# A change to a kernel

A Trainium2 kernel in Tile. Each change is traced through the code before it is run; then its result is given, and at the end why.

## The inputs

From the reference program:

~~~python
D_MODEL = 2048
BATCH = 1
SEQ = 1024
DEPTH = 1
N_MIXERS = 3
EXPAND = 2
D_INNER = EXPAND * D_MODEL
CHUNK = 128
A_GROUPS = 8
A_GROUP_DIM = D_INNER // A_GROUPS
B_GROUPS = 8
B_GROUP_DIM = D_INNER // B_GROUPS
POOL_WINDOWS = (2, 4, 8, 16)
C_GROUPS = len(POOL_WINDOWS)
C_GROUP_DIM = D_INNER // C_GROUPS
EPS = 1e-6
kernel_name = "hybrid_gmlp_fnet_pool_encoder"
_drawn_inputs = setup_inputs
def setup_inputs(seed: int = 0) -> dict:
    key = jax.random.key(seed)
    ks = jax.random.split(key, 20)
    na, nb, nc = _layers_of_kind(0), _layers_of_kind(1), _layers_of_kind(2)
    f32 = jnp.float32
    nrm = lambda k, shape, s: jax.random.normal(k, shape, f32) * s
    din = D_MODEL ** -0.5
    dout = D_INNER ** -0.5
    return {
        "x": jax.random.normal(ks[0], (BATCH, SEQ, D_MODEL), f32),
        "a_norm": 1.0 + nrm(ks[1], (na, D_MODEL), 0.05),
        "a_w_in": nrm(ks[2], (na, D_MODEL, 3 * D_INNER), din),
        "a_v_gain": 1.0 + nrm(ks[3], (na, D_INNER), 0.05),
        "a_w_s": nrm(ks[4], (na, A_GROUPS, CHUNK, CHUNK), 0.5 * CHUNK ** -0.5),
        "a_b_s": 1.0 + nrm(ks[5], (na, A_GROUPS, CHUNK), 0.1),
        "a_w_out": nrm(ks[6], (na, D_INNER, D_MODEL), dout),
        "b_norm": 1.0 + nrm(ks[7], (nb, D_MODEL), 0.05),
        "b_w_in": nrm(ks[8], (nb, D_MODEL, 2 * D_INNER), din),
        "b_w_mix": nrm(ks[9], (nb, B_GROUPS, B_GROUP_DIM, B_GROUP_DIM), B_GROUP_DIM ** -0.5),
        "b_w_out": nrm(ks[10], (nb, D_INNER, D_MODEL), dout),
        "c_norm": 1.0 + nrm(ks[11], (nc, D_MODEL), 0.05),
        "c_w_in": nrm(ks[12], (nc, D_MODEL, 2 * D_INNER), din),
        "c_w_mix": nrm(ks[13], (nc, C_GROUPS, C_GROUP_DIM, C_GROUP_DIM), C_GROUP_DIM ** -0.5),
        "c_scale": 1.0 + nrm(ks[14], (nc, D_INNER), 0.1),
        "c_w_out": nrm(ks[15], (nc, D_INNER, D_MODEL), dout),
        "final_norm": 1.0 + nrm(ks[16], (D_MODEL,), 0.05),
    }
def setup_inputs(seed=0):
    import zlib
    import numpy as np
    out = dict(_drawn_inputs(seed))
    spreads = {}
    factors = {'a_v_gain': 6.355}
    for name, (base, spread) in spreads.items():
        noise = np.random.default_rng([zlib.crc32(name.encode()), seed]).standard_normal(out[name].shape)
        drawn = base * np.exp(spread * noise) if base else spread * noise
        out[name] = __import__('jax').numpy.asarray(drawn.astype(out[name].dtype))
    for name, factor in factors.items():
        out[name] = (out[name] * factor).astype(out[name].dtype)
    return out
~~~

## The kernel

This version passes the check below.

~~~python
from contextlib import ExitStack
import concourse.bass as bass
import concourse.tile as tile
from concourse import mybir
from concourse._compat import with_exitstack
F32 = mybir.dt.float32
F32R = mybir.dt.float32r
AF = mybir.ActivationFunctionType
ALU = mybir.AluOpType
PSUM = bass.MemoryType.PSUM
DRAM = bass.MemoryType.DRAM
P = 128
EPS = 1e-6
A_OF = {1: (11, 1, 22), 2: (21, 1, 22), 3: (11,), 4: (22,), 5: (11, 1, 12), 6: (21, -1, 11), 7: (12, -1, 22)}
B_OF = {1: (11, 1, 22), 2: (11,), 3: (12, -1, 22), 4: (21, -1, 11), 5: (22,), 6: (11, 1, 12), 7: (21, 1, 22)}
IN_ORDER = (1, 2, 5, 4, 3, 7, 6)
OUT_ORDER = (3, 5, 2, 4, 1, 7, 6)
TO_C = {1: ((11, 1), (22, 1)), 2: ((21, 1), (22, -1)), 3: ((12, 1), (22, 1)), 4: ((11, 1), (21, 1)),
        5: ((12, 1), (11, -1)), 6: ((22, 1),), 7: ((11, 1),)}
DONE_AFTER = {3: (), 5: (12,), 2: (), 4: (21,), 1: (), 7: (11,), 6: (22,)}
@with_exitstack
def gmlp_kernel(ctx, tc, x, xT, g_in, w_in, gain, wsT, bsT, w_out, fnorm, out):
    nc = tc.nc
    S, D = x.shape
    E = w_out.shape[0]
    NCH = S // P
    HCH = NCH // 2
    HT = S // 2
    G = wsT.shape[0]
    C = E // G
    CB = C // P
    JI = D // P // 4
    JO = E // P // 4
    NV = G // 2
    AHEAD, LOADS = 2, 3
    main = ctx.enter_context(tc.tile_pool(name="main", bufs=1))
    ps = ctx.enter_context(tc.tile_pool(name="ps", bufs=1, space=PSUM))
    dram = ctx.enter_context(tc.tile_pool(name="dram", bufs=1, space=DRAM))
    SLOTS = {"big": 25, "hl": 6, "sum": 3, "ax": 16}
    def slot(tag, name, dt=F32):
        return main.tile([P, 2, C], dt, tag=tag, name=name, bufs=SLOTS[tag])
    def bank_set(n, name):
        return [ps.tile([P, 2, 512], F32, tag=f"set{n}_{t}", name=f"{name}_{t}") for t in range(2)]
    def const(shape, name):
        return main.tile(shape, F32, tag=name, name=name)
    g_sb = const([P, D // P], "g_sb")
    nc.gpsimd.dma_start(out=g_sb, in_=g_in)
    bs_sb = const([P, G], "bs_sb")
    nc.gpsimd.dma_start(out=bs_sb, in_=bsT)
    mhalf = const([P, NCH], "mhalf")
    nc.gpsimd.memset(mhalf, -0.5)
    ws_sb = const([P, G, P], "ws_sb")
    nc.gpsimd.dma_start(out=ws_sb, in_=wsT.rearrange("g q p -> q g p"))
    rv = const([P, NCH], "rv")
    ssv = const([P, NCH, G], "ssv")
    ssv_t = const([P, NCH], "ssv_t")
    def inv_rms(ss, width, r):
        m = main.tile([P, ss.shape[1]], F32, tag="m_inv", name="m_inv", bufs=2)
        nc.vector.tensor_scalar(out=m, in0=ss, scalar1=1.0 / width, scalar2=EPS, op0=ALU.mult, op1=ALU.add)
        nc.gpsimd.tensor_tensor(out=r, in0=m, in1=mhalf[:, : ss.shape[1]], op=ALU.pow)
    def split(raw, hi, lo):
        nc.scalar.activation(out=hi, in_=raw, func=AF.Copy)
        nc.vector.tensor_tensor(out=lo, in0=raw, in1=hi.bitcast(F32), op=ALU.subtract)
    def mm3(acc, ah, al, bh, bl, start, stop, on=False):
        nc.tensor.matmul(out=acc, lhsT=ah, rhs=bh, start=start, stop=False, skip_group_check=on)
        nc.tensor.matmul(out=acc, lhsT=ah, rhs=bl, start=False, stop=False, skip_group_check=on)
        nc.tensor.matmul(out=acc, lhsT=al, rhs=bh, start=False, stop=stop, skip_group_check=on)
    def combine(of, load, tag, name):
        if len(of) == 1:
            return load(of[0])
        a, b = load(of[0]), load(of[2])
        s = slot("sum", name)
        nc.vector.tensor_tensor(out=s, in0=a, in1=b, op=ALU.add if of[1] > 0 else ALU.subtract)
        return s
    strips = [((E + 2 * i * C), (E + (2 * i + 1) * C)) for i in range(NV)]
    strips += [(g * C, 2 * E + g * C) for g in range(G)]
    outs = [(0, C), (2 * C, 3 * C)]
    steps = [("in", s, p, j) for s in range(len(strips)) for p in IN_ORDER for j in range(JI)]
    n_in = len(steps)
    steps += [("out", s, p, j) for p in OUT_ORDER for s in range(len(outs)) for j in range(JO)]
    v_dram = [[dram.tile([P, HCH, C], F32, tag=f"v{g}_{h}", name=f"v{g}_{h}") for h in range(2)] for g in range(G)]
    y_dram = [[dram.tile([P, CB, HT], F32, tag=f"y{g}_{h}", name=f"y{g}_{h}") for h in range(2)] for g in range(G)]
    a_dram = {(p, j): [dram.tile([P, 2, HT], F32, tag=f"a{p}_{j}{l}", name=f"a{p}_{j}{l}") for l in "hl"]
              for p in IN_ORDER for j in range(JI)}
    wraw, yraw, wparts, aparts = {}, {}, {}, {}
    hx = {}
    def load_w(step, block):
        kind, s, p, j = step
        mat, cols, n = (w_in, strips, JI) if kind == "in" else (w_out, outs, JO)
        cached = kind == "in" and s > 0
        key = (kind, s, 0 if cached else p, block, j)
        if key not in wraw:
            k = ((block // 10 - 1) * n + j) * 2 * P
            col = cols[s][block % 10 - 1]
            wraw[key] = slot("big", "w_raw")
            nc.sync.dma_start(
                out=wraw[key], in_=mat[k:k + 2 * P, col:col + C].rearrange("(u p) c -> p u c", p=P))
        return wraw[key]
    def load_y(step, block):
        _, _, p, j = step
        key = (p, block, j)
        if key not in yraw:
            g, b = divmod(((block % 10 - 1) * JO + j) * 2, CB)
            yraw[key] = slot("big", "y_raw")
            nc.gpsimd.dma_start(out=yraw[key], in_=y_dram[g][block // 10 - 1][:, b:b + 2, :])
        return yraw[key]
    def prefetch(i):
        if i >= len(steps):
            return
        kind, s, p, j = step = steps[i]
        for block in B_OF[p][::2]:
            load_w(step, block)
        if kind == "in" and s > 0:
            parts = [slot("big", f"a_{l}", F32R) for l in ("hi", "lo")]
            for t, d in zip(parts, a_dram[p, j]):
                nc.sync.dma_start(out=t.bitcast(F32), in_=d)
            aparts[i] = parts
        if kind == "out" and s == 0:
            for block in A_OF[p][::2]:
                load_y(step, block)
    normal = set()
    def h_block(step, block):
        key = ((block % 10 - 1) * JI + step[3], block // 10 - 1)
        t = hx[key]
        if key not in normal:
            normal.add(key)
            for u in range(2):
                k = key[0] * 2 + u
                nc.vector.scalar_tensor_tensor(
                    out=t[:, u], in0=t[:, u], scalar=g_sb[:, k:k + 1], in1=r_b[:, key[1]],
                    op0=ALU.mult, op1=ALU.mult)
        return t
    def feed(i):
        if i >= len(steps):
            return
        kind, s, p, j = step = steps[i]
        first = kind == "in" and s == 0
        if first or (kind == "out" and s == 0):
            load = h_block if first else load_y
            raw = combine(A_OF[p], lambda b: load(step, b), "sum", "a_sum")
            parts = [slot("ax", f"a_{l}", F32R) for l in ("hi", "lo")]
            split(raw, *parts)
            aparts[i] = parts
            if first:
                for t, d in zip(parts, a_dram[p, j]):
                    nc.gpsimd.dma_start(out=d, in_=t.bitcast(F32))
        elif kind == "out":
            aparts[i] = aparts[i - JO]
        raw = combine(B_OF[p], lambda b: load_w(step, b), "sum", "w_sum")
        wparts[i] = [slot("hl", f"w_{l}", F32R) for l in ("hi", "lo")]
        split(raw, *wparts[i])
    todo = []
    def work(n):
        for _ in range(min(n, len(todo))):
            todo.pop(0)()
    ones = slot("sum", "ones")
    nc.vector.memset(ones[:, 0, :P], 1.0)
    ss_x = bank_set(0, "ss_x")[0]
    order_x = [(jj, h) for j in range(JI) for jj in (j, JI + j) for h in range(2)]
    for n, (jj, h) in enumerate(order_x):
        t = hx[jj, h] = slot("big", "x_t")
        nc.sync.dma_start(
            out=t, in_=xT[jj * 2 * P:(jj + 1) * 2 * P, h * HT:(h + 1) * HT].rearrange("(u p) c -> p u c", p=P))
        sq = slot("ax", "sq_x")
        nc.scalar.activation(out=sq, in_=t, func=AF.Square)
        for u in range(2):
            nc.tensor.matmul(out=ss_x[:, h], lhsT=ones[:, 0, :P], rhs=sq[:, u], start=n < 2 and u == 0,
                             stop=n >= len(order_x) - 2 and u == 1)
    for i in range(LOADS):
        prefetch(i)
    m_x, r_b, t_x = slot("ax", "m_x"), slot("sum", "r_b"), slot("ax", "t_x")
    nc.vector.tensor_scalar(out=m_x, in0=ss_x, scalar1=1.0 / D, scalar2=EPS, op0=ALU.mult, op1=ALU.add)
    nc.scalar.activation(out=t_x, in_=m_x, func=AF.Sqrt)
    nc.vector.reciprocal(out=r_b, in_=t_x)
    nc.vector.tensor_tensor(out=t_x, in0=r_b, in1=r_b, op=ALU.mult)
    nc.vector.scalar_tensor_tensor(out=t_x, in0=t_x, scalar=-0.5, in1=m_x, op0=ALU.mult, op1=ALU.mult)
    nc.vector.scalar_tensor_tensor(out=r_b, in0=t_x, scalar=1.5, in1=r_b, op0=ALU.add, op1=ALU.mult)
    def finish_v(g, half, t, v, gains):
        sq = slot("ax", "sq_v")
        for c in range(2):
            n = half * HCH + 2 * t + c
            nc.scalar.activation(out=sq[:, c], in_=v[:, c], func=AF.Square, accum_out=ssv[:, n, g:g + 1])
            nc.vector.tensor_tensor(out=v[:, c], in0=v[:, c], in1=gains[:, g % 2], op=ALU.mult)
        nc.gpsimd.dma_start(out=v_dram[g][half][:, 2 * t:2 * t + 2], in_=v)
    def finish_rv():
        nc.vector.tensor_reduce(out=ssv_t, in_=ssv, axis=mybir.AxisListType.X, op=ALU.add)
        inv_rms(ssv_t, E, rv)
    Q = 32
    spatial = {}
    def prepare_spatial(g, c):
        vr = slot("ax", "v_raw")
        h, t = divmod(c, 2)
        nc.gpsimd.dma_start(out=vr, in_=v_dram[g][h][:, 2 * t:2 * t + 2])
        vp = [slot("ax", f"v_{l}", F32R) for l in ("hi", "lo")]
        split(vr, *vp)
        if c % 2 == 0:
            spatial["w"] = slot("ax", "ws_hl", F32R).rearrange("p a (l b) -> p a l b", l=4)
        ws = spatial["w"]
        for u in range(2):
            n = 2 * c + u
            at = 2 * (c % 2) + u
            wh, wl = ws[:, 0, at], ws[:, 1, at]
            nc.scalar.activation(out=wh, in_=ws_sb[:, g], func=AF.Copy, scale=rv[:, n:n + 1])
            nc.vector.scalar_tensor_tensor(
                out=wl, in0=ws_sb[:, g], scalar=rv[:, n:n + 1], in1=wh.bitcast(F32),
                op0=ALU.mult, op1=ALU.subtract)
            spatial[n] = wh, wl, vp[0][:, u], vp[1][:, u]
    def apply_spatial(g, n_set, prod):
        for half in range(2):
            banks = bank_set(n_set, f"sv{g}_{half}")
            for m in range(HCH):
                sv = banks[m // 2][:, m % 2]
                wh, wl, vh, vl = spatial[half * HCH + m]
                mm3(sv, wh, wl, vh, vl, True, True)
                y = prod[half][m // 2][:, m % 2]
                nc.vector.scalar_tensor_tensor(
                    out=y, in0=sv, scalar=bs_sb[:, g:g + 1], in1=y, op0=ALU.add, op1=ALU.mult)
            for t in range(2):
                todo.append(lambda half=half, t=t: finish_y(g, half, t, prod[half][t], 0))
                todo.append(lambda half=half, t=t: finish_y(g, half, t, prod[half][t], 1))
    yts = {}
    def finish_y(g, half, t, y, c):
        if c == 0:
            yts[0] = slot("ax", "y_t").rearrange("p a (b c) -> p (a b) c", c=2 * P)
        yt = yts[0]
        yv = y[:, c].rearrange("t (b q c) -> t b q c", b=CB, q=P // Q)
        for i in range(P // Q):
            for q in range(P // Q):
                nc.vector.transpose(
                    out=yt[q * Q:(q + 1) * Q, :, c * P + i * Q:c * P + (i + 1) * Q],
                    in_=yv[i * Q:(i + 1) * Q, :, q, :])
        if c == 1:
            nc.gpsimd.dma_start(out=y_dram[g][half][:, :, 2 * t * P:2 * (t + 1) * P], in_=yt)
    def products(i, banks, fresh):
        _, _, p, j = steps[i]
        (ah, al), (bh, bl) = aparts[i], wparts[i]
        last = j == (JI if i < n_in else JO) - 1
        for u in range(2):
            for m in range(HCH):
                t = slice(m * P, (m + 1) * P)
                mm3(banks[m // 2][:, m % 2], ah[:, u, t], al[:, u, t], bh[:, u], bl[:, u],
                    fresh and j == 0 and u == 0, last and u == 1, not fresh)
    def advance(i):
        prefetch(i + LOADS)
        feed(i + AHEAD)
    for i in range(AHEAD):
        feed(i)
    i = 0
    pending = None
    for s in range(len(strips)):
        is_v = s < NV
        g = s - NV
        a, b = s % 2, (s + 1) % 2
        sets, cs, gains = {}, {}, None
        if is_v:
            gains = slot("ax", "gain_b")
            nc.gpsimd.dma_start(
                out=gains.rearrange("p a b -> p (a b)"),
                in_=gain[:, 2 * s * C:2 * (s + 1) * C].broadcast_to([P, 2 * C]))
        def act(block, t, src, s=s, g=g, is_v=is_v, cs=cs, gains=gains):
            half, n = block // 10 - 1, block % 10 - 1
            d = cs[block][t]
            nc.scalar.activation(out=d, in_=src, func=AF.Gelu_apprx_tanh if is_v or n == 0 else AF.Silu)
            if is_v:
                todo.append(lambda: finish_v(2 * s + n, half, t, d, gains))
            elif block in (11, 22):
                u = cs[10 * (half + 1) + 1][t]
                gt = cs[10 * (half + 1) + 2][t]
                todo.append(lambda: nc.vector.tensor_tensor(out=u, in0=u, in1=gt, op=ALU.mult))
        def end_of(p, banks, cs=cs, act=act):
            for t in range(2):
                if p == 1:
                    if t == 0:
                        cs[22] = [slot("ax", f"u{t}") for t in range(2)]
                    todo.append(lambda t=t: nc.scalar.activation(out=cs[22][t], in_=banks[t], func=AF.Copy))
                elif p in (2, 5):
                    todo.append(lambda t=t: nc.vector.tensor_tensor(
                        out=cs[22][t], in0=cs[22][t], in1=banks[t], op=ALU.subtract))
                elif p in (4, 3):
                    block = 21 if p == 4 else 12
                    if t == 0:
                        cs[block] = [slot("ax", f"c{block}_{t}") for t in range(2)]
                    todo.append(lambda t=t, block=block: act(block, t, banks[t]))
                else:
                    block = 11 if p == 7 else 22
                    if t == 0 and p == 7:
                        cs[11] = [slot("ax", f"c11_{t}") for t in range(2)]
                    def last(t=t, block=block):
                        nc.vector.tensor_tensor(out=cs[block][t], in0=cs[22][t], in1=banks[t], op=ALU.add)
                        act(block, t, cs[block][t])
                    todo.append(last)
        for p in IN_ORDER:
            fresh = p in (1, 2, 5)
            if fresh:
                sets[p] = bank_set(b if p == 2 else a, f"m{p}")
            chain = sets[{4: 2, 7: 2, 3: 5, 6: 5}.get(p, p)]
            if p == 2 and pending is not None:
                apply_spatial(*pending)
                pending = None
            for j in range(JI):
                advance(i)
                products(i, chain, fresh)
                if p == 1 and s > NV:
                    prepare_spatial(g - 1, j)
                work(3)
                i += 1
            end_of(p, chain)
            if p == 2 and s == NV:
                todo.append(finish_rv)
        if not is_v:
            pending = g, a ^ 1 if s + 1 == len(strips) else a, [[cs[11][t] for t in range(2)], [cs[21][t] for t in range(2)]]
    NB = D // C
    sso = [main.tile([P, HCH, NB], F32, tag=f"sso{h}", name=f"sso{h}") for h in range(2)]
    acc = {}
    fn_b = []
    finished = []
    def init_acc(s, block):
        if (s, block) in acc:
            return
        acc[s, block] = [slot("big", f"o{block}_{t}") for t in range(2)]
        col = outs[s][block % 10 - 1]
        for t in range(2):
            r0 = ((block // 10 - 1) * HCH + 2 * t) * P
            nc.gpsimd.dma_start(
                out=acc[s, block][t], in_=x[r0:r0 + 2 * P, col:col + C].rearrange("(u p) c -> p u c", p=P))
    def add_to(s, p, t, banks):
        for block, sign in TO_C[p]:
            d = acc[s, block][t]
            nc.vector.tensor_tensor(out=d, in0=d, in1=banks[t], op=ALU.add if sign > 0 else ALU.subtract)
    def squares(s, block, t):
        n = outs[s][block % 10 - 1] // C
        h = block // 10 - 1
        sq = slot("sum", "sq_o")
        for c in range(2):
            nc.scalar.activation(out=sq[:, c], in_=acc[s, block][t][:, c], func=AF.Square,
                                 accum_out=sso[h][:, 2 * t + c, n:n + 1])
    def times_fn(s, block, t):
        n = outs[s][block % 10 - 1] // C
        for c in range(2):
            d = acc[s, block][t][:, c]
            nc.vector.tensor_tensor(out=d, in0=d, in1=fn_b[n // 2][:, n % 2], op=ALU.mult)
    def finish_rows(h, m):
        ss = main.tile([P, 1], F32, tag="ss", name="ss", bufs=4)
        ro = main.tile([P, 1], F32, tag="ro", name="ro", bufs=4)
        nc.vector.tensor_reduce(out=ss, in_=sso[h][:, m], axis=mybir.AxisListType.X, op=ALU.add)
        inv_rms(ss, D, ro)
        r0 = (h * HCH + m) * P
        for s in range(2):
            for n in range(2):
                block = 10 * (h + 1) + n + 1
                d = acc[s, block][m // 2][:, m % 2]
                if n == 0:
                    nc.vector.tensor_scalar(out=d, in0=d, scalar1=ro, scalar2=None, op0=ALU.mult)
                else:
                    nc.scalar.activation(out=d, in_=d, func=AF.Copy, scale=ro)
                col = outs[s][n]
                nc.sync.dma_start(out=out[r0:r0 + P, col:col + C], in_=d)
    n_set = a ^ 1
    if pending is not None:
        work(len(todo))
        for c in range(HCH):
            prepare_spatial(G - 1, c)
        apply_spatial(pending[0], n_set, pending[2])
        pending = None
    for p in OUT_ORDER:
        for s in range(len(outs)):
            n_set ^= 1
            banks = bank_set(n_set, f"o{p}_{s}")
            last = p == OUT_ORDER[-1] and s == 1
            for j in range(JO):
                if j == JO // 2:
                    for block, _ in TO_C[p]:
                        init_acc(s, block)
                    if p == OUT_ORDER[-1] and s == 0:
                        for n in range(2):
                            fn_b.append(slot("ax", f"fn_b{n}"))
                            nc.gpsimd.dma_start(
                                out=fn_b[n].rearrange("p a b -> p (a b)"),
                                in_=fnorm[:, 2 * n * C:2 * (n + 1) * C].broadcast_to([P, 2 * C]))
                        for s_, block in finished:
                            for t in range(2):
                                todo.append(lambda s_=s_, block=block, t=t: times_fn(s_, block, t))
                        for m in range(HCH):
                            todo.append(lambda m=m: finish_rows(0, m))
                advance(i)
                products(i, banks, True)
                work(2)
                i += 1
            for t in range(2):
                todo.append(lambda p=p, s=s, t=t, banks=banks: add_to(s, p, t, banks))
            for block in DONE_AFTER[p]:
                finished.append((s, block))
                for t in range(2):
                    todo.append(lambda s=s, block=block, t=t: squares(s, block, t))
                    if p == OUT_ORDER[-1]:
                        todo.append(lambda s=s, block=block, t=t: times_fn(s, block, t))
    work(len(todo))
    for m in range(HCH):
        finish_rows(1, m)
def kernel(**inputs):
    import numpy as _np
    import concourse.bacc as _bacc
    import concourse.tile as _tile
    from concourse import mybir as _mybir
    from concourse.bass_utils import run_bass_kernel_spmd as _run
    x = _np.asarray(inputs["x"])[0]
    d = x.shape[1]
    laid = {
        "x": x,
        "xT": x.T,
        "g_in": _np.asarray(inputs["a_norm"])[0].reshape(d // P, P).T,
        "w_in": _np.asarray(inputs["a_w_in"])[0],
        "gain": _np.asarray(inputs["a_v_gain"]),
        "wsT": _np.asarray(inputs["a_w_s"])[0].transpose(0, 2, 1),
        "bsT": _np.asarray(inputs["a_b_s"])[0].T,
        "w_out": _np.asarray(inputs["a_w_out"])[0],
        "fnorm": _np.asarray(inputs["final_norm"]).reshape(1, d),
    }
    nc = _bacc.Bacc("TRN2", target_bir_lowering=False, num_devices=1)
    arrays, args = {}, []
    for name, a in laid.items():
        a = _np.ascontiguousarray(a)
        arrays[f"in_{name}"] = a
        args.append(nc.dram_tensor(f"in_{name}", a.shape, _mybir.dt.from_np(a.dtype), kind="ExternalInput").ap())
    args.append(nc.dram_tensor("out", x.shape, _mybir.dt.float32, kind="ExternalOutput").ap())
    with _tile.TileContext(nc) as tc:
        gmlp_kernel(tc, *args)
    r = _run(nc, [arrays], core_ids=[0])
    return r.results[0]["out"].reshape(inputs["x"].shape)
~~~

## The check

Each version is built for the chip and then run in the instruction-level simulator with its race detector on. The run must end, and the outputs must be finite and agree with the reference within bounds. A version can fail by a data race, a semaphore race, a deadlock, NaN or inf, wrong values, a read of memory that it has not written, or a refusal by the build. The simulator fills memory that was never written with NaN and refuses most reads of bytes that still belong to an earlier tile. Tile gives a tile its slot at its first write; tiles of one tag take their slots in the order in which the code first writes them, while other ready work may be reordered; a deadlock over slots is found when the kernel is built.

## Change 1, to the kernel above

~~~diff
--- before.py
+++ after.py
@@ -101,6 +101,8 @@
         key = (p, block, j)
         if key not in yraw:
             g, b = divmod(((block % 10 - 1) * JO + j) * 2, CB)
+            if g == G - 1 and pairs_of_y[0] < 4 * G:
+                work_all()
             yraw[key] = slot("big", "y_raw")
             nc.gpsimd.dma_start(out=yraw[key], in_=y_dram[g][block // 10 - 1][:, b:b + 2, :])
         return yraw[key]
@@ -119,17 +121,32 @@
             for block in A_OF[p][::2]:
                 load_y(step, block)
     normal = set()
-    def h_block(step, block):
+    def h_block(step, block, us=(0, 1)):
         key = ((block % 10 - 1) * JI + step[3], block // 10 - 1)
         t = hx[key]
-        if key not in normal:
-            normal.add(key)
-            for u in range(2):
+        for u in us:
+            if key + (u,) not in normal:
+                normal.add(key + (u,))
                 k = key[0] * 2 + u
                 nc.vector.scalar_tensor_tensor(
                     out=t[:, u], in0=t[:, u], scalar=g_sb[:, k:k + 1], in1=r_b[:, key[1]],
                     op0=ALU.mult, op1=ALU.mult)
         return t
+    def feed_first():
+        step = steps[0]
+        (a1, _, a2), (b1, _, b2) = A_OF[step[2]], B_OF[step[2]]
+        aparts[0] = [slot("ax", f"a_{l}", F32R) for l in ("hi", "lo")]
+        wparts[0] = [slot("hl", f"w_{l}", F32R) for l in ("hi", "lo")]
+        w1, w2 = load_w(step, b1), load_w(step, b2)
+        ws, hs = slot("sum", "w_sum"), slot("sum", "a_sum")
+        nc.vector.tensor_tensor(out=ws, in0=w1, in1=w2, op=ALU.add)
+        split(ws, *wparts[0])
+        for u in range(2):
+            t1, t2 = h_block(step, a1, (u,)), h_block(step, a2, (u,))
+            nc.vector.tensor_tensor(out=hs[:, u], in0=t1[:, u], in1=t2[:, u], op=ALU.add)
+            split(hs[:, u], *[t[:, u] for t in aparts[0]])
+        for t, d in zip(aparts[0], a_dram[step[2], 0]):
+            nc.gpsimd.dma_start(out=d, in_=t.bitcast(F32))
     def feed(i):
         if i >= len(steps):
             return
@@ -149,13 +166,21 @@
         raw = combine(B_OF[p], lambda b: load_w(step, b), "sum", "w_sum")
         wparts[i] = [slot("hl", f"w_{l}", F32R) for l in ("hi", "lo")]
         split(raw, *wparts[i])
-    todo = []
-    def work(n):
-        for _ in range(min(n, len(todo))):
-            todo.pop(0)()
-    ones = slot("sum", "ones")
-    nc.vector.memset(ones[:, 0, :P], 1.0)
-    ss_x = bank_set(0, "ss_x")[0]
+    soon, later = [], []
+    def work(us=2.8):
+        while soon or (later and us > 0):
+            cost, what = (soon or later).pop(0)
+            us -= cost
+            what()
+    def work_all():
+        while soon or later:
+            work(1e9)
+    ones = slot("ax", "ones")
+    nc.vector.memset(ones, 1.0)
+    eye = ones[:, 1, :P]
+    nc.gpsimd.affine_select(
+        out=eye, in_=ones[:, 0, :P], pattern=[[-1, P]], compare_op=ALU.is_equal, fill=0.0, base=0, channel_multiplier=1)
+    ss_x, r_ps = bank_set(1, "ss_x")
     order_x = [(jj, h) for j in range(JI) for jj in (j, JI + j) for h in range(2)]
     for n, (jj, h) in enumerate(order_x):
         t = hx[jj, h] = slot("big", "x_t")
@@ -163,25 +188,36 @@
             out=t, in_=xT[jj * 2 * P:(jj + 1) * 2 * P, h * HT:(h + 1) * HT].rearrange("(u p) c -> p u c", p=P))
         sq = slot("ax", "sq_x")
         nc.scalar.activation(out=sq, in_=t, func=AF.Square)
-        for u in range(2):
-            nc.tensor.matmul(out=ss_x[:, h], lhsT=ones[:, 0, :P], rhs=sq[:, u], start=n < 2 and u == 0,
-                             stop=n >= len(order_x) - 2 and u == 1)
+        nc.vector.tensor_tensor(out=sq[:, 0], in0=sq[:, 0], in1=sq[:, 1], op=ALU.add)
+        nc.tensor.matmul(out=ss_x[:, h], lhsT=ones[:, 0, :P], rhs=sq[:, 0], start=n < 2, stop=n >= len(order_x) - 2)
     for i in range(LOADS):
         prefetch(i)
-    m_x, r_b, t_x = slot("ax", "m_x"), slot("sum", "r_b"), slot("ax", "t_x")
-    nc.vector.tensor_scalar(out=m_x, in0=ss_x, scalar1=1.0 / D, scalar2=EPS, op0=ALU.mult, op1=ALU.add)
-    nc.scalar.activation(out=t_x, in_=m_x, func=AF.Sqrt)
-    nc.vector.reciprocal(out=r_b, in_=t_x)
-    nc.vector.tensor_tensor(out=t_x, in0=r_b, in1=r_b, op=ALU.mult)
-    nc.vector.scalar_tensor_tensor(out=t_x, in0=t_x, scalar=-0.5, in1=m_x, op0=ALU.mult, op1=ALU.mult)
-    nc.vector.scalar_tensor_tensor(out=r_b, in0=t_x, scalar=1.5, in1=r_b, op0=ALU.add, op1=ALU.mult)
-    def finish_v(g, half, t, v, gains):
-        sq = slot("ax", "sq_v")
-        for c in range(2):
-            n = half * HCH + 2 * t + c
-            nc.scalar.activation(out=sq[:, c], in_=v[:, c], func=AF.Square, accum_out=ssv[:, n, g:g + 1])
-            nc.vector.tensor_tensor(out=v[:, c], in0=v[:, c], in1=gains[:, g % 2], op=ALU.mult)
-        nc.gpsimd.dma_start(out=v_dram[g][half][:, 2 * t:2 * t + 2], in_=v)
+    by_chunk = "p a (b c) -> p (a b) c"
+    d_x = slot("ax", "d_x")
+    dv = d_x.rearrange(by_chunk, c=P)
+    eyes = eye.rearrange("p (a c) -> p a c", a=1).broadcast_to([P, NCH, P])
+    nc.vector.tensor_tensor(out=dv, in0=ss_x.rearrange(by_chunk, c=P), in1=eyes, op=ALU.mult)
+    ss_t = const([P, NCH], "ss_t")
+    rx = const([P, NCH], "rx")
+    nc.vector.tensor_reduce(out=ss_t, in_=dv, axis=mybir.AxisListType.X, op=ALU.add)
+    inv_rms(ss_t, D, rx)
+    r_b = slot("sum", "r_b")
+    for h in range(2):
+        for n in range(HCH):
+            nc.vector.tensor_scalar(
+                out=d_x[:, h, n * P:(n + 1) * P], in0=eye, scalar1=rx[:, h * HCH + n:h * HCH + n + 1], scalar2=None,
+                op0=ALU.mult)
+        nc.tensor.matmul(out=r_ps[:, h], lhsT=ones[:, 0, :P], rhs=d_x[:, h], start=True, stop=True)
+        nc.scalar.activation(out=r_b[:, h], in_=r_ps[:, h], func=AF.Copy)
+    def finish_v(g, half, t, c, v, gains):
+        if c == 0:
+            sqs[0] = slot("ax", "sq_v")
+        n = half * HCH + 2 * t + c
+        nc.scalar.activation(out=sqs[0][:, c], in_=v[:, c], func=AF.Square, accum_out=ssv[:, n, g:g + 1])
+        nc.vector.tensor_tensor(out=v[:, c], in0=v[:, c], in1=gains[:, g % 2], op=ALU.mult)
+        if c == 1:
+            nc.gpsimd.dma_start(out=v_dram[g][half][:, 2 * t:2 * t + 2], in_=v)
+    sqs = {}
     def finish_rv():
         nc.vector.tensor_reduce(out=ssv_t, in_=ssv, axis=mybir.AxisListType.X, op=ALU.add)
         inv_rms(ssv_t, E, rv)
@@ -205,45 +241,47 @@
                 out=wl, in0=ws_sb[:, g], scalar=rv[:, n:n + 1], in1=wh.bitcast(F32),
                 op0=ALU.mult, op1=ALU.subtract)
             spatial[n] = wh, wl, vp[0][:, u], vp[1][:, u]
-    def apply_spatial(g, n_set, prod):
-        for half in range(2):
-            banks = bank_set(n_set, f"sv{g}_{half}")
-            for m in range(HCH):
-                sv = banks[m // 2][:, m % 2]
-                wh, wl, vh, vl = spatial[half * HCH + m]
-                mm3(sv, wh, wl, vh, vl, True, True)
-                y = prod[half][m // 2][:, m % 2]
-                nc.vector.scalar_tensor_tensor(
-                    out=y, in0=sv, scalar=bs_sb[:, g:g + 1], in1=y, op0=ALU.add, op1=ALU.mult)
-            for t in range(2):
-                todo.append(lambda half=half, t=t: finish_y(g, half, t, prod[half][t], 0))
-                todo.append(lambda half=half, t=t: finish_y(g, half, t, prod[half][t], 1))
+    def apply_spatial(g, half, n_set, prod):
+        banks = bank_set(n_set, f"sv{g}_{half}")
+        for m in range(HCH):
+            sv = banks[m // 2][:, m % 2]
+            wh, wl, vh, vl = spatial[half * HCH + m]
+            mm3(sv, wh, wl, vh, vl, True, True)
+            y = prod[m // 2][:, m % 2]
+            nc.vector.scalar_tensor_tensor(
+                out=y, in0=sv, scalar=bs_sb[:, g:g + 1], in1=y, op0=ALU.add, op1=ALU.mult)
+        for m in range(HCH):
+            for part in range(P // Q):
+                later.append((1.2, lambda m=m, part=part: finish_y(g, half, m, part, prod[m // 2])))
     yts = {}
-    def finish_y(g, half, t, y, c):
-        if c == 0:
+    def finish_y(g, half, m, i, y):
+        t, c = divmod(m, 2)
+        if c == 0 and i == 0:
             yts[0] = slot("ax", "y_t").rearrange("p a (b c) -> p (a b) c", c=2 * P)
         yt = yts[0]
         yv = y[:, c].rearrange("t (b q c) -> t b q c", b=CB, q=P // Q)
-        for i in range(P // Q):
-            for q in range(P // Q):
-                nc.vector.transpose(
-                    out=yt[q * Q:(q + 1) * Q, :, c * P + i * Q:c * P + (i + 1) * Q],
-                    in_=yv[i * Q:(i + 1) * Q, :, q, :])
-        if c == 1:
+        for q in range(P // Q):
+            nc.vector.transpose(
+                out=yt[q * Q:(q + 1) * Q, :, c * P + i * Q:c * P + (i + 1) * Q],
+                in_=yv[i * Q:(i + 1) * Q, :, q, :])
+        if c == 1 and i == P // Q - 1:
             nc.gpsimd.dma_start(out=y_dram[g][half][:, :, 2 * t * P:2 * (t + 1) * P], in_=yt)
-    def products(i, banks, fresh):
+            pairs_of_y[0] += 1
+    pairs_of_y = [0]
+    def products(i, banks, fresh, ms=range(4)):
         _, _, p, j = steps[i]
         (ah, al), (bh, bl) = aparts[i], wparts[i]
         last = j == (JI if i < n_in else JO) - 1
         for u in range(2):
-            for m in range(HCH):
+            for m in ms:
                 t = slice(m * P, (m + 1) * P)
                 mm3(banks[m // 2][:, m % 2], ah[:, u, t], al[:, u, t], bh[:, u], bl[:, u],
                     fresh and j == 0 and u == 0, last and u == 1, not fresh)
     def advance(i):
         prefetch(i + LOADS)
         feed(i + AHEAD)
-    for i in range(AHEAD):
+    feed_first()
+    for i in range(1, AHEAD):
         feed(i)
     i = 0
     pending = None
@@ -262,25 +300,26 @@
             d = cs[block][t]
             nc.scalar.activation(out=d, in_=src, func=AF.Gelu_apprx_tanh if is_v or n == 0 else AF.Silu)
             if is_v:
-                todo.append(lambda: finish_v(2 * s + n, half, t, d, gains))
+                for c in range(2):
+                    later.append((0.7, lambda c=c: finish_v(2 * s + n, half, t, c, d, gains)))
             elif block in (11, 22):
                 u = cs[10 * (half + 1) + 1][t]
                 gt = cs[10 * (half + 1) + 2][t]
-                todo.append(lambda: nc.vector.tensor_tensor(out=u, in0=u, in1=gt, op=ALU.mult))
+                soon.append((1.2, lambda: nc.vector.tensor_tensor(out=u, in0=u, in1=gt, op=ALU.mult)))
         def end_of(p, banks, cs=cs, act=act):
             for t in range(2):
                 if p == 1:
                     if t == 0:
                         cs[22] = [slot("ax", f"u{t}") for t in range(2)]
-                    todo.append(lambda t=t: nc.scalar.activation(out=cs[22][t], in_=banks[t], func=AF.Copy))
+                    soon.append((0, lambda t=t: nc.scalar.activation(out=cs[22][t], in_=banks[t], func=AF.Copy)))
                 elif p in (2, 5):
-                    todo.append(lambda t=t: nc.vector.tensor_tensor(
-                        out=cs[22][t], in0=cs[22][t], in1=banks[t], op=ALU.subtract))
+                    soon.append((1.2, lambda t=t: nc.vector.tensor_tensor(
+                        out=cs[22][t], in0=cs[22][t], in1=banks[t], op=ALU.subtract)))
                 elif p in (4, 3):
                     block = 21 if p == 4 else 12
                     if t == 0:
                         cs[block] = [slot("ax", f"c{block}_{t}") for t in range(2)]
-                    todo.append(lambda t=t, block=block: act(block, t, banks[t]))
+                    soon.append((0, lambda t=t, block=block: act(block, t, banks[t])))
                 else:
                     block = 11 if p == 7 else 22
                     if t == 0 and p == 7:
@@ -288,27 +327,32 @@
                     def last(t=t, block=block):
                         nc.vector.tensor_tensor(out=cs[block][t], in0=cs[22][t], in1=banks[t], op=ALU.add)
                         act(block, t, cs[block][t])
-                    todo.append(last)
+                    soon.append((1.2, last))
         for p in IN_ORDER:
             fresh = p in (1, 2, 5)
             if fresh:
                 sets[p] = bank_set(b if p == 2 else a, f"m{p}")
             chain = sets[{4: 2, 7: 2, 3: 5, 6: 5}.get(p, p)]
             if p == 2 and pending is not None:
-                apply_spatial(*pending)
+                work(0)
+                apply_spatial(g - 1, 0, b, pending[0])
+                apply_spatial(g - 1, 1, a, pending[1])
                 pending = None
             for j in range(JI):
                 advance(i)
                 products(i, chain, fresh)
                 if p == 1 and s > NV:
                     prepare_spatial(g - 1, j)
-                work(3)
+                    work(0.8)
+                else:
+                    work()
                 i += 1
             end_of(p, chain)
             if p == 2 and s == NV:
-                todo.append(finish_rv)
+                work_all()
+                finish_rv()
         if not is_v:
-            pending = g, a ^ 1 if s + 1 == len(strips) else a, [[cs[11][t] for t in range(2)], [cs[21][t] for t in range(2)]]
+            pending = [[cs[11][t] for t in range(2)], [cs[21][t] for t in range(2)]]
     NB = D // C
     sso = [main.tile([P, HCH, NB], F32, tag=f"sso{h}", name=f"sso{h}") for h in range(2)]
     acc = {}
@@ -327,16 +371,16 @@
         for block, sign in TO_C[p]:
             d = acc[s, block][t]
             nc.vector.tensor_tensor(out=d, in0=d, in1=banks[t], op=ALU.add if sign > 0 else ALU.subtract)
-    def squares(s, block, t):
+    def squares(s, block, t, cs=(0, 1)):
         n = outs[s][block % 10 - 1] // C
         h = block // 10 - 1
         sq = slot("sum", "sq_o")
-        for c in range(2):
+        for c in cs:
             nc.scalar.activation(out=sq[:, c], in_=acc[s, block][t][:, c], func=AF.Square,
                                  accum_out=sso[h][:, 2 * t + c, n:n + 1])
-    def times_fn(s, block, t):
+    def times_fn(s, block, t, cs=(0, 1)):
         n = outs[s][block % 10 - 1] // C
-        for c in range(2):
+        for c in cs:
             d = acc[s, block][t][:, c]
             nc.vector.tensor_tensor(out=d, in0=d, in1=fn_b[n // 2][:, n % 2], op=ALU.mult)
     def finish_rows(h, m):
@@ -355,13 +399,7 @@
                     nc.scalar.activation(out=d, in_=d, func=AF.Copy, scale=ro)
                 col = outs[s][n]
                 nc.sync.dma_start(out=out[r0:r0 + P, col:col + C], in_=d)
-    n_set = a ^ 1
-    if pending is not None:
-        work(len(todo))
-        for c in range(HCH):
-            prepare_spatial(G - 1, c)
-        apply_spatial(pending[0], n_set, pending[2])
-        pending = None
+    n_set = a
     for p in OUT_ORDER:
         for s in range(len(outs)):
             n_set ^= 1
@@ -379,24 +417,42 @@
                                 in_=fnorm[:, 2 * n * C:2 * (n + 1) * C].broadcast_to([P, 2 * C]))
                         for s_, block in finished:
                             for t in range(2):
-                                todo.append(lambda s_=s_, block=block, t=t: times_fn(s_, block, t))
+                                later.append((1.4, lambda s_=s_, block=block, t=t: times_fn(s_, block, t)))
                         for m in range(HCH):
-                            todo.append(lambda m=m: finish_rows(0, m))
+                            later.append((1.2, lambda m=m: finish_rows(0, m)))
+                if pending is not None and j < 3:
+                    prepare_spatial(G - 1, j)
+                if pending is not None and j == 3:
+                    prepare_spatial(G - 1, j)
+                    work(0)
+                    for half in range(2):
+                        apply_spatial(G - 1, half, n_set ^ 1, pending[half])
+                    pending = None
                 advance(i)
-                products(i, banks, True)
-                work(2)
+                if not last or j < JO - 2:
+                    products(i, banks, True)
+                work()
                 i += 1
+            if last:
+                work_all()
+                for m in range(HCH):
+                    for ii in (i - 2, i - 1):
+                        products(ii, banks, True, (m,))
+                    block = DONE_AFTER[p][0]
+                    d = acc[s, block][m // 2][:, m % 2]
+                    nc.vector.tensor_tensor(out=d, in0=d, in1=banks[m // 2][:, m % 2], op=ALU.add)
+                    squares(s, block, m // 2, (m % 2,))
+                    times_fn(s, block, m // 2, (m % 2,))
+                    finish_rows(1, m)
+                continue
             for t in range(2):
-                todo.append(lambda p=p, s=s, t=t, banks=banks: add_to(s, p, t, banks))
+                soon.append((1.2 * len(TO_C[p]), lambda p=p, s=s, t=t, banks=banks: add_to(s, p, t, banks)))
             for block in DONE_AFTER[p]:
                 finished.append((s, block))
                 for t in range(2):
-                    todo.append(lambda s=s, block=block, t=t: squares(s, block, t))
+                    soon.append((0, lambda s=s, block=block, t=t: squares(s, block, t)))
                     if p == OUT_ORDER[-1]:
-                        todo.append(lambda s=s, block=block, t=t: times_fn(s, block, t))
-    work(len(todo))
-    for m in range(HCH):
-        finish_rows(1, m)
+                        later.append((1.4, lambda s=s, block=block, t=t: times_fn(s, block, t)))
 def kernel(**inputs):
     import numpy as _np
     import concourse.bacc as _bacc
~~~

### Trace

1. Hunks in the diff's order:
   - `load_y` may call `work_all()` when `g == G - 1`.
   - `h_block` takes `us`, and `feed_first` is new (tags ax, hl, sum).
   - `todo` becomes `soon`/`later` with costs.
   - `ones` moves from tag sum to ax and carries an identity. `ss_x` and `r_ps` use set 1, and `d_x`, `ss_t`, `rx` are new.
   - `finish_v` is cut by `c`.
   - `apply_spatial` is per half, with bank sets b and a.
   - `finish_y` is cut into quarters and counts `pairs_of_y`.
   - `finish_rv` runs directly after `work_all()`.
   - The last group's `prepare_spatial`/`apply_spatial` move into the first out chain, at j = 0..3.
   - The last out chain defers two `products` and works row by row.

   Constants: HCH 4, G 8, C 512, JI 4, JO 8, NV 4, 12 strips. SLOTS: big 25, hl 6, sum 3, ax 16, all unchanged.

2. Startup. `ones` is written by `nc.vector.memset(ones, 1.0)`, then `affine_select` rewrites `ones[:, 1, :P]` from `ones[:, 0, :P]`. Both are SBUF, so GpSimd is legal there. `ss_x` rows are all equal to the column sums. Multiplying by the identity per 128-chunk and reducing leaves the sum for token n*128+p in `ss_t[p, n]`. `inv_rms` gives `rx`, and ones times the scaled identity broadcasts it back into `r_ps`, one bank per h. Each bank has `start=True`, and `r_b` is copied by ScalarE. Only one PSUM input appears per VectorE instruction. Values close.

3. Space: 50 slots of 4096 bytes are 204800. `ws_sb` adds 4096 and the small constants about 900, giving about 209.8 thousand bytes. `ss_t` and `rx` add 64. Usable space is about 208 KiB = 212992 bytes by the Trainium skill (SBUF). It fits.

4. `feed_first` on tag sum: `r_b`, `w_sum`, `a_sum` make 3 of 3, and the last two end with their splits. Each half u is normalised once by key `(…, u)`, and a later `h_block` call finds both u done. `normal` keys agree. Closed.

5. Queue order. `work` empties `soon` before anything in `later`. After p=2 the subtraction reads set b in p=5's first step, before p=4 accumulates on it. After p=5 it is flushed in p=4's first step, before p=3. `finish_v` items c=0 and c=1 stay adjacent in FIFO order, so `sqs[0]` is the right tile. `work_all(); finish_rv()` at s=4 follows every strip-3 square. Closed.

6. Bank sets at p=2, s>4: is `m1` on set a still unread when sv half 1 takes set a? `work(0)` runs the copy into `cs[22]` first. Set b was last read by the previous p=6, flushed at p=1 j=0. Closed.

7. Tag ax in a middle strip. Products of the previous group hold 4, four `prepare_spatial` calls hold 8 `vp` and 2 `ws`, and `cs[22]` takes 2 at `work(0)`: 16 of 16. `vr` has ended by then. The earlier group's 32 transposes are drained by about the end of p=4 (12 in p=2, 10 in p=5, 10 in p=4). It fits exactly, and the matmuls that follow release 10.

8. Tag ax in the out phase. For s=0 each `feed` writes two ax parts, and s=1 uses `aparts[i] = aparts[i - JO]`. So parts of out step 0 cannot be released before out step 8. Strip 11's last two steps have already fed out steps 0 and 1: 4 slots. `pending` holds `cs[11]` and `cs[21]`: 4 slots, until `finish_y` has transposed them. Question: do the interleaved `prepare_spatial` calls fit?

9. First-write order on ax by the new code:
   - j=0: c0 (vr, vp, vp, ws), then parts 2
   - j=1: c1 (vr, vp, vp), then parts 3
   - j=2: c2 (vr, vp, vp, ws), then parts 4
   - j=3: c3 (vr, vp, vp), then parts 5 from `advance`, then `y_t` from `work()`

   `apply_spatial` at j=3 appends the transposes after c3, and `yts[0] = slot("ax", "y_t")` is written only when `work()` runs after `advance(i)`.

10. Walk, with every ready reorder allowed. Products 4, parts 0 and 1 take 4, `cs[22]` takes 2: 10. c0 makes 14, then 13 when vr ends. Parts 2 make 15, and `cs[22]` ends at j=0's `work()`: 13. c1 reaches 16, then 15 after vr. Parts 3: hi takes slot 16, lo waits. The matmuls of half 0 need only c0 and c1, so they may run early; they release 4 vp and one ws. Parts 3 finish at 4 + 8 = 12.

11. c2 needs vr, two vp and ws: 16, then 15. Parts 4: hi takes 16, lo waits. The half-1 matmuls for n = 4, 5 need only c2, and set1_0 is free after half 0, so c2's two vp are released. The second `ws` stays, since c3 also writes and reads it. Parts 4 complete: products 4 + parts 10 + ws 1 = 15.

12. c3: `vr` takes slot 16. Now `split(vr, *vp)` needs a slot for vp hi and another for vp lo. Who can release one?
   - `vr` is released only after vp lo is written from it.
   - `ws` needs c3's weights and matmuls, and the matmuls need vp.
   - Products of half 0 are released only by transposes into `y_t`, whose first write is behind vp and parts 5 on the same tag. Products of half 1 are also released only by transposes into `y_t`, and the one of m=2,3 also needs c3.
   - Parts 0 need `products` of out step 8. That writes `o3_1` on set 1; its set1_1 tile is behind sv of half 1, m=2,3, which needs c3. `wparts` of step 8 are also behind earlier hl tiles: with three pairs of slots, pair 7 needs `products(4)`, which can run, so the hl chain alone does not decide; the set1_1 wait does.

   No holder can let go. The need at that point is 10 + 4 + 1 + 1 + 2 = 18 slots against 16.

13. Does `load_y`'s `work_all()` help by bringing `y_t` forward? For p=3 block 11, `g = j // 2` is 0..3, never 7, so it is not called there. g=7 first comes at p=5, j=6, far later. The removed code did all four preparations with only parts 0 and 1 alive, which is two part pairs fewer before c3 and a third before c3's neighbours; there 4 + 4 + ws + vr + 2 fits once half 0 has been applied.

14. Remaining places. The y reads follow the writes by FIFO order and the count `4 * G` = 32 = 8 groups × 4 pairs. The last chain's deferred two `products` keep `start` only at j=0, and `stop` falls on j=7, u=1. `work_all()` precedes the row loop, so the other blocks of half 1 are multiplied first. Nothing further is met there.

15. The finding is a wait cycle on tag ax in the first out chain: c3's `vp` waits for slots whose holders wait for c3 or for `y_t` behind it. It rests on the order of first writes within a tag, not on timing, so it stands on every schedule. The forecast is a deadlock found at build; data races, values and operands give no earlier fault.

Verdict before the run: it deadlocks (chance of passing: 6 in 100).

### Result

The version deadlocked.

~~~text
DeadlockException: Deadlock detected!
Tile v_hi_14409 (needed by I-14411, InstActivation from kernel.py::62) is waiting for a slot of tag 'ax' of pool 'main' (bufs=16); all of that tag's slots are held by a_hi_14171, a_hi_14211, a_hi_14266, a_hi_14322, a_hi_14373, a_lo_14172, a_lo_14212, a_lo_14267, a_lo_14323, a_lo_14374, c11_0_14087, c11_1_14088, c21_0_13805, c21_1_13806, v_raw_14407, ws_hl_14362.
Tile w_hi_14624 (needed by I-14626, InstActivation from kernel.py::62) is waiting for a slot of tag 'hl' of pool 'main' (bufs=6); all of that tag's slots are held by w_hi_14465, w_hi_14526, w_hi_14576, w_lo_14466, w_lo_14527, w_lo_14577.
Tile w_sum_14754 (needed by I-14755, InstTensorTensor from kernel.py::73) is waiting for a slot of tag 'sum' of pool 'main' (bufs=3); all of that tag's slots are held by w_sum_14622, w_sum_14668, w_sum_14716.
Tile y_raw_14996 (needed by I-14997, InstDMACopy from kernel.py::107) is waiting for a slot of tag 'big' of pool 'main' (bufs=25); all of that tag's slots are held by o12_0_14506, o12_0_14891, o12_1_14507, o12_1_14892, o22_0_14510, o22_0_14895, o22_1_14511, o22_1_14896, w_raw_14712, w_raw_14714, w_raw_14750, w_raw_14752, w_raw_14798, w_raw_14800, w_raw_14844, w_raw_14846, w_raw_14899, w_raw_14901, w_raw_14946, w_raw_14994, y_raw_14371, y_raw_14457, y_raw_14518, y_raw_14948, y_raw_14950.
If the tiles on a line above must be live at the same time, raise bufs= for their tag or give some of them another tag.
  line 482, in kernel: with _tile.TileContext(nc) as tc:
~~~

## Trying a fix

Step 12 found it: `v_hi_14409` waits on `ax` while five `a_hi`/`a_lo` pairs, four products (`c11`, `c21`), `v_raw_14407` and `ws_hl_14362` hold all 16. The spatial work must precede the growth in parts, and each `y_t` needs its first write before parts 7.

~~~diff
--- before.py
+++ after.py
@@ -421,16 +421,15 @@
                         for m in range(HCH):
                             later.append((1.2, lambda m=m: finish_rows(0, m)))
-                if pending is not None and j < 3:
-                    prepare_spatial(G - 1, j)
-                if pending is not None and j == 3:
-                    prepare_spatial(G - 1, j)
+                if pending is not None:
                     work(0)
-                    for half in range(2):
-                        apply_spatial(G - 1, half, n_set ^ 1, pending[half])
-                    pending = None
+                    for c in (2 * j, 2 * j + 1):
+                        prepare_spatial(G - 1, c)
+                    apply_spatial(G - 1, j, n_set ^ 1, pending[j])
+                    if j == 1:
+                        pending = None
                 advance(i)
                 if not last or j < JO - 2:
                     products(i, banks, True)
-                work()
+                work(6.5 if p == OUT_ORDER[0] and s == 0 else 2.8)
                 i += 1
             if last:
~~~

Half 0 peaks at 14 slots. At j=1, c3 can fill 16, but c2's matmuls and the transposes into `y_t` are ready and release slots. Six transposes per step put the last `y_t` first write at j=4, before parts 7 at j=5; parts 0 to 7 then take exactly 16. The exact fit and the final chain, where `fn_b` makes 18 and step 8 must run ahead as in the passing version, are the remaining risks. Chance of passing: 82 in 100.

The patched version passed the check.

The run confirms that the patched order builds and passes; it was not run on a chip, and neither of its two edits, the moved spatial work and the larger `work` budget, was tested alone. It cures the fault, giving up the one-preparation-per-step spread and later transposes. "must precede the growth in parts" is too strong: c2 and c3 follow parts 2. "Six transposes per step" is false: six `finish_y` calls make 24. Nor is a `y_t` write before parts 7 shown necessary. The `fn_b` count of 18 remains.

## Why change 1 failed

The deciding rule is the stated Tile rule: tiles of one tag are first written in code order, so a later `ax` write such as `y_t` cannot overtake c3's tiles. Before the change, all four preparations stood ahead of the chain, with only pairs 0 and 1 live. The build stops, so no program exists and nothing reaches a chip.

The trace in hindsight. Steps 8 to 12 decided it: the count of holders in step 12, before `v_hi`, is the message's, and c3's hi tile is the one refused. That also settles the doubts of steps 10 and 11: c0, c1 and c2 had released their `vp`, and parts 3 and 4 had found slots.

Three steps are false in part. Step 7 speaks of "32 transposes"; they are 32 `finish_y` calls of four transposes each. Step 12 says "the `hl` chain alone does not decide"; pair 8 of `hl` needs `products` of step 5, whose parts 5 lie behind c3 in `ax`, so that chain holds step 8 by itself. Step 13 says "two part pairs fewer before c3 and a third before c3's neighbours"; the code writes three more pairs, 2, 3 and 4, before c3, so the removed code had three fewer there. The forecast rests on none of the three.

Step 12's wait of step 8 on set 1 fits the code; the message does not name that bank. The patched version passed, so the check met no second fault behind the first.

To carry over. When work that takes slots of a tag is moved into a loop that also writes long-lived tiles of that tag, list the first writes in code order and count the live holders at each one, including tiles that a later pass reuses. Where no fixed engine order, manual dependency, barrier or control-flow block holds the releasing work back, as here, a count above the slots is a deadlock only where no holder can be released without a tile that waits behind; otherwise the work that releases one may run ahead.
